# A change to a kernel

A Trainium2 kernel in raw Bass. Each change is traced through the code before it is run; then its result is given, and at the end why.

## The inputs

From the reference program:

~~~python
D_MODEL = 1024
BATCH = 1
SEQ = 256
DEPTH = 1
PLE_DIM = 256
MIX_WIDTH = D_MODEL
GDN_WIDTH = MIX_WIDTH // 2
HGRN_WIDTH = MIX_WIDTH - GDN_WIDTH
HEAD_DIM = 128
GDN_HEADS = GDN_WIDTH // HEAD_DIM
HGRN_HEADS = HGRN_WIDTH // HEAD_DIM
CONV_WIDTH = 4
GDN_CHUNK = 64
HGRN_CHUNK = 16
D_FF = 4 * D_MODEL
EPS = 1e-6
OFF_GDN_QKV = 0
OFF_GDN_Z = OFF_GDN_QKV + 3 * GDN_WIDTH
OFF_GDN_A = OFF_GDN_Z + GDN_WIDTH
OFF_GDN_B = OFF_GDN_A + GDN_HEADS
OFF_HG_F = OFF_GDN_B + GDN_HEADS
OFF_HG_I = OFF_HG_F + HGRN_WIDTH
OFF_HG_Q = OFF_HG_I + HGRN_WIDTH
OFF_HG_G = OFF_HG_Q + HGRN_WIDTH
IN_COLS = OFF_HG_G + HGRN_WIDTH
N_META = 16
D_MIX = D_MODEL
D_SC = D_MIX // 2
D_CF = D_MIX - D_SC
N_GROUPS_SC = 8
N_GROUPS_CF = 8
SC_WIDTH = 3
CF_WIDTH = 31
D_IN = 3 * D_SC + 2 * D_CF
PEER_HEADS = 8
PEER_N_KEYS = 128
PEER_N_EXPERTS = PEER_N_KEYS * PEER_N_KEYS
PEER_D_KEY = 256
PEER_D_HALF = PEER_D_KEY // 2
PEER_TOPK = 16
PEER_CHUNK = 256
_drawn_inputs = setup_inputs
def setup_inputs(seed=0):
    out = dict(first_inputs(seed))
    for name, value in second_inputs(seed + 1).items():
        if name != "x":
            out[name + "_2"] = value
    return out
def setup_inputs(seed=0):
    import zlib
    import numpy as np
    out = dict(_drawn_inputs(seed))
    spreads = {}
    factors = {'gdn_a_log': 3.465,
     'gdn_dt_bias': 7.044,
     'gdn_norm': 3.982,
     'hgrn_norm': 3.323,
     'post_mix_norm': 2.894,
     'pre_mlp_norm': 3.158,
     'post_mlp_norm': 9.367,
     'ple_norm': 17.365,
     'norm_mix_g_2': 3.244,
     'cf_conv_b_2': 10.276,
     'cf_ln_g_2': 26.144,
     'cf_ln_b_2': 25.012,
     'out_norm_g_sc_2': 29.18,
     'out_norm_g_cf_2': 25.795,
     'norm_ffn_g_2': 19.804,
     'final_norm_g_2': 8.018}
    for name, (base, spread) in spreads.items():
        noise = np.random.default_rng([zlib.crc32(name.encode()), seed]).standard_normal(out[name].shape)
        drawn = base * np.exp(spread * noise) if base else spread * noise
        out[name] = __import__('jax').numpy.asarray(drawn.astype(out[name].dtype))
    for name, factor in factors.items():
        out[name] = (out[name] * factor).astype(out[name].dtype)
    return out
~~~

## The kernel

This version passes the check below. Parts that the changes do not touch are left out, as marked.

~~~python
from contextlib import ExitStack
import concourse.bass as bass
from concourse import mybir
F32 = mybir.dt.float32
U32 = mybir.dt.uint32
F32R = mybir.dt.float32r
BF16 = mybir.dt.bfloat16
ALU = mybir.AluOpType
ACT = mybir.ActivationFunctionType
AX_X = mybir.AxisListType.X
P = 128
D = 1024
T = 256
NT = T // P
KD = D // P
HALF = 512
NH = 4
NC = NH * NT
META = 16
FF = 4096
EPS = 1e-6
SC_TAPS, CF_TAPS, GDN_TAPS = 3, 31, 4
# ... lines 23 to 30 left out
S = 2
# ... lines 32 to 38 left out
G_QKV = TILES_FQ
# ... lines 40 to 45 left out
G_GATE = G_PLE + 2
G_IN2 = G_GATE + 8
G_OUT2 = G_IN2 + 20
G_WQ = G_OUT2 + 8
# ... lines 50 to 53 left out
PEER_BODY = 4
G_V = G_PEER + N_KEYS
ROUTED = 56
U_EXP = 44
# ... lines 58 to 63 stand in the diff
_at = 0
for _name, _n in (("pre_mix", 8), ("head_norm", 2), ("pre_mlp", 8), ("mix2", 8), ("ffn2", 8),
                  ("gdn_conv", 12 * GDN_TAPS), ("sc_conv", 4 * SC_TAPS), ("cf_conv", 4 * CF_TAPS),
                  ("cf_b", 4), ("ln_g", 4), ("ln_b", 4), ("on_sc", 4), ("on_cf", 4)):
    COLS[_name] = _at
    _at += _n
NCOLS = _at
C_IDENT, C_ONES, C_TRI, C_LAST = 0, 128, 256, 384
# ... lines 72 to 77 left out
C_NEGHALF = C_IOTA16 + 16
C_EPS = C_NEGHALF + 16
NCONST = C_EPS + 1
def two_stack_kernel(nc, x_in, pT_in, consts_in, cols_in, rows_in, small_in, wab_in, meta_in,
                     stream_in, out):
    ctx = ExitStack()
    with ctx:
        def sb(name, shape, dt=F32):
            return ctx.enter_context(nc.sbuf_tensor(name, shape, dt))
        def sem(name):
            return ctx.enter_context(nc.semaphore(name))
# ... lines 89 to 98 left out
        cols = sb("cols", [P, NCOLS])
# ... lines 100 to 106 left out
        bank = [ctx.enter_context(nc.psum_tensor(f"bank{b}", [P, HALF], F32)) for b in range(8)]
        taken = [0]
        def area(*shape):
            n = 1
            for s in shape:
                n *= s
            a = arena[:, taken[0]:taken[0] + n]
            taken[0] += n
            assert taken[0] <= ARENA, taken[0]
            if len(shape) == 2:
                return a.rearrange("p (a b) -> p a b", a=shape[0])
            if len(shape) == 3:
                return a.rearrange("p (a b c) -> p a b c", a=shape[0], b=shape[1])
            if len(shape) == 4:
                return a.rearrange("p (a b c d) -> p a b c d", a=shape[0], b=shape[1], c=shape[2])
            return a
# ... lines 123 to 162 left out
        for l in range(1, LEVELS):
            at = sum(NC * P >> n for n in range(1, l))
            totals.append(tot[:, at:at + (NC * P >> l)])
# ... lines 166 to 169 left out
        state = arena[:, hg + 2 * D:hg + 2 * D + HALF]
        qs = arena[:, hg + 2 * D + HALF:hg + 3 * D]
# ... lines 172 to 178 left out
        pT = area(2, T)
        pT_hi, pT_lo = split_area("pT", 2, T)
        gsig = area(NT, D)
        hn_meta = area(D)
# ... lines 183 to 198 stand in the diff
        u_free = 84
        taken[0] = max(taken[0], u_free * T)
        scores = area(NT * NHH, N_KEYS)
        scores2 = area(N_KEYS)
# ... lines 203 to 215 left out
        ident = consts[:, C_IDENT:C_IDENT + P]
        ones = consts[:, C_ONES:C_ONES + P]
        iota = consts[:, C_IOTA:C_IOTA + P]
        iota16 = consts[:, C_IOTA16:C_IOTA16 + TOPK]
        neghalf = consts[:, C_NEGHALF:C_NEGHALF + 16]
        eps_col = consts[:, C_EPS:C_EPS + 1]
# ... lines 222 to 249 left out
        def col(name, i):
            return cols[:, COLS[name] + i:COLS[name] + i + 1]
# ... lines 252 to 266 left out
        logs = sb("logs", [P, 32])
        lnk, lnb, gplus, gbeta = (logs[:, 8 * n:8 * n + 8] for n in range(4))
        mstat = sb("mstat", [P, 96])
# ... lines 270 to 273 left out
        rqs = mstat[:, 64:72]
        ssq = [mstat[:, 72:76], mstat[:, 76:80]]
        ms = [mstat[:, 80:82], mstat[:, 82:84]]
# ... lines 277 to 282 stand in the diff
        hi_used = sem("hi_used")
        tiles_done = sem("tiles_done")
        front_in = sem("front_in")
# ... lines 286 to 290 left out
        act_step, dve_step, pool_step = sem("act_step"), sem("dve_step"), sem("pool_step")
# ... lines 292 to 295 left out
        tr_hi, tr_lo = sem("tr_hi"), sem("tr_lo")
# ... lines 297 to 320 left out
        scaled_out, gsig_out = sem("scaled_out"), sem("gsig_out")
        meta_sq, meta_rstd, meta_n, meta_full, meta_out, meta_in_hT = (
            sem("meta_sq"), sem("meta_rstd"), sem("meta_n"), sem("meta_full"), sem("meta_out"), sem("meta_in_hT"))
# ... lines 324 to 331 stand in the diff
            sem("pk_full"), sem("pk_out"), sem("hot1_ready"), sem("hot2_ready"), sem("g_full"), sem("w_out"))
        gel_out, wgt_out, peer_full = sem("gel_out"), sem("wgt_out"), sem("peer_full")
        hot1_eq, late_out = sem("hot1_eq"), sem("late_out")
# ... lines 335 to 341 stand in the diff
            for s in range(R):
                sp_eng.dma_start(ring[:, s, :], stream_in[s]).then_inc(slot_full[s], 16)
            with sp_eng.Fori(1, G_END // R) as i:
                for s in range(R):
                    sp_eng.wait_ge(lo_done, i * R + (s - R + 1))
                    sp_eng.dma_start(ring[:, s, :], stream_in[bass.ds(i * R + s, 1), :, :].rearrange("a p n -> p (a n)"))\
                          .then_inc(slot_full[s], 16)
            for s in range(PAD):
                sp_eng.wait_ge(lo_done, G_END + s - R + 1)
# ... lines 351 to 355 left out
        def _(pe):
            def tile(g):
                pe.wait_ge(hi_done, g + 1)
                return g % S, g + 1
            def product(o, a, b, first, last):
                nc.tensor.matmul(o, a[0], b[0], start=first, stop=False)
                nc.tensor.matmul(o, a[0], b[1], start=False, stop=False)
                return nc.tensor.matmul(o, a[1], b[0], start=False, stop=last)
# ... lines 364 to 367 left out
            def hT_block(n, k):
                pe.wait_ge(tr_lo, KD * n + k + 1)
            def transposes(n):
                src = transposed[n]
# ... lines 372 to 381 left out
            def passes(w, outs, stage_wait=None):
                slot, low = w
                for low_part in (False, True):
                    if low_part:
                        mm.then_inc(hi_used, 1)
                        pe.wait_ge(lo_done, low)
                    for o, x, part, tile_is_lhs, first, last in outs:
                        for xp in ((x[0],) if low_part else x):
                            wp = (w_lo if low_part else w_hi)[:, slot, part]
                            a, b = (wp, xp) if tile_is_lhs else (xp, wp)
                            if stage_wait is not None and not low_part and xp is x[0]:
# ... lines 393 to 395 left out
                mm.then_inc(tiles_done, 1)
                return mm
            def out_block(w, o, cols_of, stage=None):
                blocks = iter(range(KD))
# ... lines 400 to 402 left out
            def row_tile(w, lhs_of, b0, first, last):
                passes(w, [(bank[b0 + 2 * t + c][:, :], lhs_of(t), slice(c * HALF, (c + 1) * HALF), False, first, last)
                           for t in range(NT) for c in range(2)])
            def rows_out(g0, n, lhs, b0=0, stage=None):
                for k in range(n):
                    w = tile(g0 + k)
                    if stage is not None:
                        hT_block(stage, k)
                    row_tile(w, lambda t: lhs(k, t), b0, k == 0, k == n - 1)
# ... lines 412 to 588 left out
            with pe.Fori(0, MLP_ROUNDS) as i:
# ... lines 590 to 594 left out
                for m in range(8):
# ... lines 596 to 598 left out
                    row_tile((s, i * 16 + (G_MLP + 8 + m + 1)),
# ... lines 600 to 603 left out
            rows_out(G_PLE, 2, lambda k, t: (pT_hi[:, k, t * P:(t + 1) * P], pT_lo[:, k, t * P:(t + 1) * P]), 4)
            transposes(3)
            pe.wait_ge(scaled_out, 12)
            rows_out(G_GATE, 8, hT_lhs, 4, stage=3)
            transposes(4)
            pe.wait_ge(meta_in_hT, 1)
            def taken_in2(j):
                if j < 8:
                    pe.wait_ge(gg_out if j % 2 == 0 else u_out, j // 2 + 1)
                else:
                    pe.wait_ge((cg_out, m_out, bg_out)[(j - 8) % 3], (j - 8) // 3 + 1)
            for m in range(20):
                w = tile(G_IN2 + m)
                if m >= 4:
# ... lines 618 to 639 stand in the diff
                if m >= 4:
                    pe.wait_ge(qT_out, m - 3)
                out_block(w, bank[4 + m % 4][:, 0:T], slice(0, T), 5 if m == 0 else None)
            pe.wait_ge(qT_out, NHH)
            for n in range(2):
                slot, low = tile(G_KEYS + n)
                pe.wait_ge(lo_done, low)
                for t in range(NT):
                    for q in range(8):
                        hh, kq = 8 * n + q, slice(q * P, (q + 1) * P)
                        o = bank[4 * t + hh // 4][:, (hh % 4) * P:(hh % 4 + 1) * P]
                        tt = slice(t * P, (t + 1) * P)
# ... lines 652 to 655 left out
                mm.then_inc(tiles_done, 1)
# ... lines 657 to 705 left out
        def _(act):
            steps = [0]
            def link(ins):
                ins.then_inc(act_step, 1)
                steps[0] += 1
                act.wait_ge(act_step, steps[0])
# ... lines 712 to 719 left out
            def his(g0, n):
                for g in range(g0, g0 + n):
                    hi(g + S)
            def halves(buf):
                return [buf[:, t, c * HALF:(c + 1) * HALF] for t in range(NT) for c in range(2)]
            def blocks_out(n):
                for k in range(KD):
                    if k % 2 == 0:
                        act.wait_ge(tr_full, 4 * n + k // 2 + 1)
                    src = bank[k // 2][:, (k % 2) * T:(k % 2 + 1) * T]
# ... lines 730 to 755 left out
            for m in range(8):
                hi(m + S)
                act.wait_ge(tiles_done, m + 1)
                src = bank[4 + m % 4][:, 0:T]
# ... lines 760 to 767 left out
            for m in range(12):
# ... lines 769 to 771 left out
                nc.scalar.activation(conv[:, m, :], bank[4 + (G_QKV + m) % 4][:, 0:T], ACT.Copy,
                                     scale=cols[:, w + 3:w + 4]).then_inc(tap_out, 1)
# ... lines 774 to 811 left out
            for hd in range(NH):
                ins = nc.scalar.activation(tailc[:, hd:hd + 1], bank[1][:, 40 + 2 * hd:41 + 2 * hd], ACT.Exp,
                                           bias=cc(nadj, 2 * hd))
# ... lines 815 to 823 left out
            nc.scalar.activation(attX.rearrange("p h n -> p (h n)"), bank[0][:, :], ACT.Copy).then_inc(attx_out, 1)
# ... lines 825 to 828 left out
            act.wait_ge(tiles_done, G_Z + 4)
# ... lines 830 to 836 left out
            act.wait_ge(tiles_done, G_G + 4)
# ... lines 838 to 841 left out
            for hd in range(NH):
                ins = nc.scalar.activation(ktail[:, hd, :], bank[2][:, hd * P:(hd + 1) * P], ACT.Copy,
                                           scale=cc(tailc, hd))
            ins.then_inc(kt_out, 1)
            for l in range(1, LEVELS):
                for b in range(2):
                    act.wait_ge(t_full, 2 * (l - 1) + b + 1)
                    nc.scalar.activation(quad(tsb, b), bank4(b), ACT.Copy).then_inc(t_out, 1)
                if l <= NT:
                    act.wait_ge(ob_full, 1)
                    nc.scalar.activation(osb[:, l - 1, NH:8, :], bank4(5 + l), ACT.Copy).then_inc(ob_out, 1)
            act.wait_ge(st_full, 1)
            nc.scalar.activation(state, bank[2][:, :], ACT.Copy).then_inc(st_out, 1)
# ... lines 855 to 862 left out
            act.wait_ge(tiles_done, G_OUT + 8)
# ... lines 864 to 867 left out
            with act.Fori(0, MLP_ROUNDS) as i:
                for m in range(8):
                    hi(G_MLP + m + S, i, 16)
                    act.wait_ge(tiles_done, i * 16 + (G_MLP + m + 1))
# ... lines 872 to 876 left out
            nc.scalar.activation(pT_hi[:, :, :], pT, ACT.Copy).then_inc(pT_high, 1)
            his(G_PLE, 2)
            act.wait_ge(mlp_full, 1)
            squares(3, [bank[q][:, :] for q in range(4)])
            act.wait_ge(tiles_done, G_PLE + 2)
            squares(4, [bank[4 + q][:, :] for q in range(4)])
            blocks_out(3)
            his(G_GATE, 8)
            act.wait_ge(tiles_done, G_GATE + 8)
            for t in range(NT):
                for c in range(2):
                    nc.scalar.activation(gsig[:, t, c * HALF:(c + 1) * HALF], bank[4 + 2 * t + c][:, :], ACT.Sigmoid)\
# ... lines 889 to 937 stand in the diff
                his(G_WQ + m, 1)
                act.wait_ge(tiles_done, G_WQ + m + 1)
                nc.scalar.activation(qT_hi[:, m, :], bank[4 + m % 4][:, 0:T], ACT.Copy).then_inc(qT_high, 1)
            his(G_KEYS, 2)
            act.wait_ge(tiles_done, G_KEYS + 2)
            for b in range(8):
                nc.scalar.activation(scores[:, 4 * b:4 * b + 4, :], bank4(b), ACT.Copy)\
                    .then_inc(sc_out, 1)
            def gelu_rounds(first, last):
                with act.Fori(first, last) as i:
                    for j in range(PEER_BODY):
                        g = G_PEER + j
                        hi(g + S, i, PEER_BODY)
                        act.wait_ge(tiles_done, i * PEER_BODY + (g + 1))
# ... lines 952 to 958 left out
            def gelu_split(e, gated):
                hi(G_PEER + e + S)
                act.wait_ge(tiles_done, G_PEER + e + 1)
                src = bank[4 + e % 4]
# ... lines 963 to 969 left out
            def gate_rows(s):
                act.wait_ge(hot1_eq, s + 1)
                for n in range(4):
                    ins = nc.scalar.activation(hot1[:, s % 2, n, :], hot1[:, s % 2, n, :], ACT.Copy,
                                               scale=idxT[:, 2, 4 * s + n:4 * s + n + 1])
# ... lines 975 to 982 left out
            def wgt_high(j, at):
                nc.scalar.activation(wgt_hi[:, j % 2, :], act_all[:, at, :], ACT.Copy).then_inc(wgt_step, 1)
# ... lines 985 to 988 left out
            with act.Fori(0, N_KEYS // PEER_BODY - 1) as i:
                for j in range(PEER_BODY):
                    hi(G_V + j + S, i, PEER_BODY)
                    act.wait_ge(tiles_done, i * PEER_BODY + (G_V + j + 1))
                    nc.scalar.activation(wgt_hi[:, j % 2, :],
                                         act_all[:, bass.ds(i * PEER_BODY + (j + 2), 1), :].rearrange("p a t -> p (a t)"),
                                         ACT.Copy).then_inc(wgt_step, 1)
            for n in range(N_KEYS - PEER_BODY, N_KEYS):
                hi(G_V + n + S)
                if n + 2 < N_KEYS:
                    act.wait_ge(tiles_done, G_V + n + 1)
# ... lines 1000 to 1005 left out
        def _(pool):
            steps = [0]
            def link(ins):
                ins.then_inc(pool_step, 1)
                steps[0] += 1
                pool.wait_ge(pool_step, steps[0])
            def inv_rms(n):
# ... lines 1013 to 1016 left out
                nc.gpsimd.tensor_tensor(rstd[n % 2], ms[n % 2], neghalf[:, 0:NT], ALU.pow).then_inc(rstd_done, 1)
# ... lines 1018 to 1020 left out
            link(nc.gpsimd.tensor_scalar(mss[0:META, 1:2], mss[0:META, 0:1], 1.0 / D, EPS, ALU.mult, ALU.add))
            nc.gpsimd.tensor_tensor(mss[0:META, 2:3], mss[0:META, 1:2], neghalf[0:META, 0:1], ALU.pow)\
# ... lines 1023 to 1030 left out
            nc.gpsimd.tensor_tensor(rqk, rqk, neghalf, ALU.pow).then_inc(rqk_done, 1)
# ... lines 1032 to 1037 left out
                nc.gpsimd.tensor_tensor(levels[l % 2], lmat, over(consts[:, C_MASK + l * P:C_MASK + (l + 1) * P], NC),
                                        ALU.mult).then_inc(lvl_ready, 1)
            pool.wait_ge(hsum_done, 1)
            link(nc.gpsimd.tensor_scalar(hsum, hsum, 1.0 / P, EPS, ALU.mult, ALU.add))
# ... lines 1042 to 1053 stand in the diff
                pool.wait_ge(tiles_done, round_ * PEER_BODY + (g - S + 1))
                nc.gpsimd.tensor_tensor(w_lo[:, g % S, :], ring[:, g % R, :], w_hi[:, g % S, :].bitcast(F32),
                                        ALU.subtract).then_inc(lo_done, 1)
            pool.wait_ge(lo_done, G_PEER + S)
# ... lines 1058 to 1064 left out
        def _(dve):
            steps = [0]
            def link(ins):
                ins.then_inc(dve_step, 1)
                steps[0] += 1
                dve.wait_ge(dve_step, steps[0])
# ... lines 1071 to 1075 left out
            def blocks_out(n):
                for k in range(KD):
                    if k % 2 == 0:
                        dve.wait_ge(tr_hi, KD * n + k + 2)
                    src = bank[k // 2][:, (k % 2) * T:(k % 2 + 1) * T]
                    o = slice(hT_at[n], hT_at[n] + T)
                    nc.vector.scalar_tensor_tensor(hT_lo[:, k, o], src, block_scale(n, k), hT_hi[:, k, o].bitcast(F32),
                                                   ALU.mult, ALU.subtract).then_inc(tr_lo, 1)
            def lo(g, round_=0, per=0):
                dve.wait_ge(hi_done, round_ * per + (g + 1))
                if g >= S:
                    dve.wait_ge(tiles_done, round_ * per + (g - S + 1))
                nc.vector.tensor_tensor(w_lo[:, g % S, :], ring[:, g % R, :], w_hi[:, g % S, :].bitcast(F32),
                                        ALU.subtract).then_inc(lo_done, 1)
            def los(g0, n):
                for g in range(g0, g0 + n):
                    lo(g + S)
# ... lines 1093 to 1101 left out
            def add_rows(src):
                for t in range(NT):
                    nc.vector.tensor_tensor(h[:, t, :], h[:, t, :], src[:, t, :], ALU.add).then_inc(added, 1)
# ... lines 1105 to 1122 left out
            for m in range(12):
                lo(G_QKV + m + S)
                dve.wait_ge(tiles_done, G_QKV + m + 1)
                src = bank[4 + (G_QKV + m) % 4][:, 0:T]
# ... lines 1127 to 1237 left out
            for b in range(2):
                nc.vector.tensor_tensor(quad(yinv, b), over(ident, 4), bank4(b), ALU.subtract).then_inc(xy_ready, 1)
# ... lines 1240 to 1249 left out
            for l in range(1, LEVELS):
                s = 1 << l
                for b in range(2):
# ... lines 1253 to 1256 left out
                    nc.vector.tensor_tensor(x, x, dx, ALU.subtract).then_inc(xy_ready, 1)
# ... lines 1258 to 1299 left out
            dve.sem_inc(mid_out, 2)
            with dve.Fori(0, MLP_ROUNDS) as i:
                for m in range(8):
# ... lines 1303 to 1309 left out
                    nc.vector.tensor_tensor(mid_lo[:, m, :], mid[:, m % 2, :], mid_hi[:, m, :].bitcast(F32),
                                            ALU.subtract).then_inc(mid_out, 1)
# ... lines 1312 to 1314 left out
            nc.vector.tensor_tensor(pT_lo[:, :, :], pT, pT_hi[:, :, :].bitcast(F32), ALU.subtract).then_inc(pT_split, 1)
            los(G_PLE, 2)
            scaled_rows(3, 0, 1, post)
            add_rows(post)
            for t in range(NT):
                dve.wait_ge(added, 3 + t)
                dve.sem_inc(normed_done, 1)
            scaled_rows(4, 4, 2, emb)
            blocks_out(3)
            los(G_GATE, 8)
# ... lines 1325 to 1328 left out
            dve.wait_ge(tiles_done, G_GATE + 8)
            link(nc.vector.tensor_copy(hT_hi[:, :, 0:META], metaT[:, :, :]))
            nc.vector.tensor_tensor(hT_lo[:, :, 0:META], metaT[:, :, :], hT_hi[:, :, 0:META].bitcast(F32), ALU.subtract)\
                .then_inc(meta_in_hT, 1)
            nc.vector.memset(upad[:, :, 0:14], 0.0)
# ... lines 1334 to 1411 stand in the diff
            blocks_out(5)
            for m in range(NHH):
                los(G_WQ + m, 1)
                dve.wait_ge(qT_high, m + 1)
                nc.vector.tensor_tensor(qT_lo[:, m, :], bank[4 + m % 4][:, 0:T], qT_hi[:, m, :].bitcast(F32),
                                        ALU.subtract).then_inc(qT_out, 1)
            los(G_KEYS, 2)
# ... lines 1419 to 1424 left out
            def row(buf, at):
                return buf[:, bass.ds(at, 1), :].rearrange("p a n -> p (a n)")
# ... lines 1427 to 1441 left out
            for t in range(NT):
                for j, (op, arg) in enumerate(((ALU.logical_shift_right, 4), (ALU.bitwise_and, 15))):
# ... lines 1444 to 1446 left out
                    key = idxf[:, t, :, :].rearrange("p (h two) k -> p h two k", two=2)[:, :, j, :]
# ... lines 1448 to 1465 left out
            dve.sem_inc(pk_out, 1)
# ... lines 1467 to 1494 left out
            dve.wait_ge(lo_done, G_V + S)
# ... lines 1496 to 1540 left out
def _layout(np, a):
# ... lines 1542 to 1554 left out
    for at, name in ((G_I, "i"), (G_Z, "z"), (G_G, "g")):
# ... lines 1556 to 1572 left out
    def taps(w):
        return w.reshape(w.shape[0], -1, P).transpose(2, 1, 0).reshape(P, -1)
    cols = np.concatenate([
# ... lines 1576 to 1606 left out
~~~

## The check

Each version is built for the chip and then run in the instruction-level simulator with its race detector on. The run must end, and the outputs must be finite and agree with the reference within bounds. A version can fail by a data race, a semaphore race, a deadlock, NaN or inf, wrong values, a read of memory that it has not written, or a refusal by the build. The simulator fills memory that was never written with NaN and refuses most reads of bytes that still belong to an earlier tile.

## Change 1, to the kernel above

~~~diff
--- before.py
+++ after.py
@@ -58,6 +58,8 @@
 GROUPS = T // 4
 PAIRED = ROUTED + 2
 TAIL = PAIRED + GROUPS
+SHARED = (17, 18)
+PROD = 4
 assert G_PEER % R == 0 and G_MLP % R == 0 and G_END % R == 0 and PEER_BODY % R == 0
 assert ROUTED % PEER_BODY == 0 and U_EXP % PEER_BODY == 0 and TAIL <= N_KEYS
 COLS = {}
@@ -183,16 +185,21 @@
         meta_raw = gsig[:, 0, :]
         meta_junk = gsig[:, 1, :]
         taken[0] = taken_shared
+        UPAD = META + T + 14
         sgate = area(2, META + T)
-        upad = area(NH, META + T + 14)
+        upad = area(2, UPAD)
+        u_bank = [bank[b][:, 0:UPAD] for b in range(NH)]
+        prod = area(PROD, T)
+        pacc = area(2, T)
+        SHARED_AT = (0, CF_TAPS - SHARED[0])
         cfacc = area(NH, T)
         cgs = area(2, META + T)
         mconv = area(2, T + 2)
         scacc = area(NH, T)
-        yT = area(KD, T)
         yT_hi, yT_lo = split_area("yT", KD, T)
         sq2 = area(NH, T)
-        rstd2 = area(2, T)
+        sq_sc = area(NH, T)
+        std = area(T)
         taken[0] = taken_shared
         qT_hi, qT_lo = split_area("qT", NHH, T)
         act_all = arena[:, :].rearrange("p (e t) -> p e t", t=T)
@@ -277,6 +284,8 @@
         rstd = [mstat[:, 84:86], mstat[:, 86:88]]
         mss = mstat[:, 88:92]
         zeros = sb("zeros", [P, P // 2])
+        rms2 = sb("rms2", [P, 8])
+        rms_sc, rms_cf, r_sc, r_cf = (rms2[:, 2 * n:2 * n + 2] for n in range(4))
         slot_full = [sem(f"slot_full{s}") for s in range(R)]
         hi_done = sem("hi_done")
         lo_done = sem("lo_done")
@@ -324,8 +333,10 @@
         gg_out, u_out, cg_out, m_out, bg_out = sem("gg_out"), sem("u_out"), sem("cg_out"), sem("m_out"), sem("bg_out")
         cf_done, mean_full, cen_out, cen_sq, var_full, rs_act = (
             sem("cf_done"), sem("mean_full"), sem("cen_out"), sem("cen_sq"), sem("var_full"), sem("rs_act"))
-        ln_out, ln_silu, y_sq, y_full, yT_out, sc_done = (
-            sem("ln_out"), sem("ln_silu"), sem("y_sq"), sem("y_full"), sem("yT_out"), sem("sc_done"))
+        ln_out, ln_silu, y_sq, sc_sq = sem("ln_out"), sem("ln_silu"), sem("y_sq"), sem("sc_sq")
+        first_tap, prod_out, pool_tap, sc_full, cf_full, rms_out, rms_done, sc_added = (
+            sem("first_tap"), sem("prod_out"), sem("pool_tap"), sem("sc_full"), sem("cf_full"), sem("rms_out"),
+            sem("rms_done"), sem("sc_added"))
         qT_out, sc_out, gate_in, gate_exp, picked_done = (
             sem("qT_out"), sem("sc_out"), sem("gate_in"), sem("gate_exp"), sem("picked_done"))
         pk_full, pk_out, hot1_ready, hot2_ready, g_full, w_out = (
@@ -335,7 +346,6 @@
         wab_split, pT_high, pT_split = sem("wab_split"), sem("pT_high"), sem("pT_split")
         mid_step, wgt_step = sem("mid_step"), sem("wgt_step")
         yT_high, yT_ready, qT_high = sem("yT_high"), sem("yT_ready"), sem("qT_high")
-        Y_AT = [5, 6, 7, 8, 1, 2, 3, 4]
         block = ctx.enter_context(nc.Block())
         @block.sync
         def _(sp_eng):
@@ -618,22 +628,54 @@
                     taken_in2(m - 4)
                 else:
                     pe.wait_ge(gsig_out, 4)
-                off, width = (META, T) if m >= 8 and (m - 8) % 3 == 2 else (0, META + T)
+                off, width = (0, META + T) if m < 8 else (META, T) if (m - 8) % 3 == 2 else (META - 2, T + 2)
                 out_block(w, bank[4 + m % 4][:, 0:width], slice(off, off + width), 4 if m == 0 else None)
-            def column_sums(b, operand):
-                for k in range(NH):
-                    mm = nc.tensor.matmul(bank[b][:, 0:T], ones, operand[:, k, :], start=(k == 0), stop=(k == NH - 1))
+            def column_sums(o, operand, blocks):
+                for b in blocks:
+                    mm = nc.tensor.matmul(o, ones, operand[:, b, :], start=(b == 0), stop=(b == NH - 1))
                 return mm
+            def token_sums(o, operand):
+                for t in range(NT):
+                    for b in range(NH):
+                        mm = nc.tensor.matmul(o[:, t:t + 1], operand[:, b, t * P:(t + 1) * P], ones[:, 0:1],
+                                              start=(b == 0), stop=(b == NH - 1))
+                return mm
+            def out2_tile(k, b0):
+                w = tile(G_OUT2 + k)
+                row_tile(w, lambda t: (yT_hi[:, k, t * P:(t + 1) * P], yT_lo[:, k, t * P:(t + 1) * P]), b0,
+                         k % NH == 0, k % NH == NH - 1)
+            mean, var, sc_ssq, cf_ssq = bank[0][:, 0:T], bank[0][:, T:2 * T], bank[1][:, 0:NT], bank[4][:, 0:NT]
+            for b in range(NH):
+                taken_in2(16 + b)
+            pe.wait_ge(cf_done, 2)
+            column_sums(mean, cfacc, (0, 1))
+            pe.wait_ge(yT_ready, 1)
+            out2_tile(0, 4)
             pe.wait_ge(cf_done, NH)
-            column_sums(0, cfacc).then_inc(mean_full, 1)
+            column_sums(mean, cfacc, (2, 3)).then_inc(mean_full, 1)
+            pe.wait_ge(yT_ready, 2)
+            out2_tile(1, 4)
+            pe.wait_ge(sc_sq, NH)
+            token_sums(sc_ssq, sq_sc).then_inc(sc_full, 1)
+            pe.wait_ge(yT_ready, 3)
+            out2_tile(2, 4)
             pe.wait_ge(cen_sq, NH)
-            column_sums(1, sq2).then_inc(var_full, 1)
+            column_sums(var, sq2, range(NH)).then_inc(var_full, 1)
+            pe.wait_ge(yT_ready, 4)
+            out2_tile(3, 4)
+            pe.wait_ge(rs_act, 1)
+            pe.wait_ge(rms_out, 1)
+            pe.wait_ge(yT_ready, 5)
+            out2_tile(4, 0)
+            pe.wait_ge(yT_ready, 6)
+            out2_tile(5, 0)
+            pe.wait_ge(yT_ready, 7)
+            out2_tile(6, 0)
             pe.wait_ge(y_sq, NH)
-            column_sums(2, sq2).then_inc(y_full, 1)
-            pe.wait_ge(y_sq, 2 * NH)
-            column_sums(3, sq2).then_inc(y_full, 1)
+            pe.wait_ge(sc_added, 1)
+            token_sums(cf_ssq, sq2).then_inc(cf_full, 1)
             pe.wait_ge(yT_ready, KD)
-            rows_out(G_OUT2, 8, lambda k, t: (yT_hi[:, k, t * P:(t + 1) * P], yT_lo[:, k, t * P:(t + 1) * P]), 4)
+            out2_tile(7, 0)
             transposes(5)
             for m in range(NHH):
                 w = tile(G_WQ + m)
@@ -889,49 +931,75 @@
                         .then_inc(gsig_out, 1)
             squares(5, halves(h), 6)
             blocks_out(4)
-            for b in range(NH):
-                his(G_IN2 + 2 * b, 1)
-                act.wait_ge(tiles_done, G_IN2 + 2 * b + 1)
-                if b >= 2:
-                    act.wait_ge(u_out, b - 1)
-                nc.scalar.activation(sgate[:, b % 2, :], bank[4 + (2 * b) % 4][:, 0:META + T], ACT.Sigmoid)\
-                    .then_inc(gg_out, 1)
-                his(G_IN2 + 2 * b + 1, 1)
+            def product(b, k):
+                n = products[0]
+                if n >= PROD:
+                    act.wait_ge(pool_tap, n - PROD + 1)
+                nc.scalar.activation(prod[:, n % PROD, :], upad[:, b, k:k + T], ACT.Copy,
+                                     scale=col("cf_conv", b * CF_TAPS + k)).then_inc(prod_out, 1)
+                products[0] += 1
+            products = [0]
+            for m in range(8):
+                b = m // 2
+                his(G_IN2 + m, 1)
+                if m % 2 == 0:
+                    act.wait_ge(tiles_done, G_IN2 + m + 1)
+                    if b >= 2:
+                        act.wait_ge(u_out, b - 1)
+                    nc.scalar.activation(sgate[:, b % 2, :], bank[4 + m % 4][:, 0:META + T], ACT.Sigmoid).then_inc(gg_out, 1)
+                    if b:
+                        act.wait_ge(u_out, b)
+                        nc.scalar.activation(cfacc[:, b - 1, :], u_bank[b - 1][:, 0:T], ACT.Identity,
+                                             scale=col("cf_conv", (b - 1) * CF_TAPS), bias=col("cf_b", b - 1))\
+                            .then_inc(first_tap, 1)
+                if 2 <= m < 6:
+                    for k in range(SHARED[0] + 4 * (m - 2), min(SHARED[0] + 4 * (m - 1), CF_TAPS)):
+                        product(0, k)
+                if m >= 6:
+                    for k in range(SHARED[1] + 4 * (m - 6), SHARED[1] + 4 * (m - 5)):
+                        product(1, k)
+            act.wait_ge(u_out, NH)
+            nc.scalar.activation(cfacc[:, 3, :], u_bank[3][:, 0:T], ACT.Identity,
+                                 scale=col("cf_conv", 3 * CF_TAPS), bias=col("cf_b", 3)).then_inc(first_tap, 1)
+            for k in range(SHARED[1] + 8, CF_TAPS):
+                product(1, k)
+            def gained(k, acc, gain):
+                nc.scalar.activation(yT_hi[:, k, :], acc[:, k % NH, :], ACT.Copy, scale=col(gain, k % NH))\
+                    .then_inc(yT_high, 1)
             for b in range(NH):
                 m = 8 + 3 * b
                 his(G_IN2 + m, 1)
                 act.wait_ge(tiles_done, G_IN2 + m + 1)
                 if b >= 2:
                     act.wait_ge(m_out, b - 1)
-                nc.scalar.activation(cgs[:, b % 2, :], bank[4 + m % 4][:, 0:META + T], ACT.Copy).then_inc(cg_out, 1)
-                his(G_IN2 + m + 1, 2)
+                nc.scalar.activation(cgs[:, b % 2, 0:T + 2], bank[4 + m % 4][:, 0:T + 2], ACT.Copy).then_inc(cg_out, 1)
+                his(G_IN2 + m + 1, 1)
+                if b:
+                    act.wait_ge(bg_out, b)
+                    gained(b - 1, scacc, "on_sc")
+                    nc.scalar.activation(sq_sc[:, b - 1, :], scacc[:, b - 1, :], ACT.Square).then_inc(sc_sq, 1)
+                his(G_IN2 + m + 2, 1)
+            act.wait_ge(bg_out, NH)
+            gained(3, scacc, "on_sc")
+            nc.scalar.activation(sq_sc[:, 3, :], scacc[:, 3, :], ACT.Square).then_inc(sc_sq, 1)
+            his(G_OUT2, 1)
             for b in range(NH):
                 act.wait_ge(cen_out, b + 1)
                 nc.scalar.activation(sq2[:, b, :], cfacc[:, b, :], ACT.Square).then_inc(cen_sq, 1)
+            his(G_OUT2 + 1, 2)
             act.wait_ge(var_full, 1)
-            nc.scalar.activation(rstd2[:, 0, :], bank[1][:, 0:T], ACT.Sqrt, scale=1.0 / HALF, bias=eps_col)\
-                .then_inc(rs_act, 1)
+            nc.scalar.activation(std, bank[0][:, T:2 * T], ACT.Sqrt, scale=1.0 / HALF, bias=eps_col).then_inc(rs_act, 1)
+            his(G_OUT2 + 3, 1)
             for b in range(NH):
                 act.wait_ge(ln_out, b + 1)
                 nc.scalar.activation(cfacc[:, b, :], cfacc[:, b, :], ACT.Silu, scale=col("ln_g", b),
                                      bias=col("ln_b", b)).then_inc(ln_silu, 1)
-            act.wait_ge(ln_silu, NH)
+            for b in range(NH):
+                act.wait_ge(ln_silu, b + 1)
+                gained(NH + b, cfacc, "on_cf")
             for b in range(NH):
                 nc.scalar.activation(sq2[:, b, :], cfacc[:, b, :], ACT.Square).then_inc(y_sq, 1)
-            act.wait_ge(y_full, 1)
-            act.wait_ge(sc_done, NH)
-            for b in range(NH):
-                nc.scalar.activation(sq2[:, b, :], scacc[:, b, :], ACT.Square).then_inc(y_sq, 1)
-            nc.scalar.activation(rstd2[:, 1, :], bank[2][:, 0:T], ACT.Sqrt, scale=1.0 / HALF, bias=eps_col)\
-                .then_inc(rs_act, 1)
-            act.wait_ge(y_full, 2)
-            act.wait_ge(ln_out, NH)
-            nc.scalar.activation(rstd2[:, 0, :], bank[3][:, 0:T], ACT.Sqrt, scale=1.0 / HALF, bias=eps_col)\
-                .then_inc(rs_act, 1)
-            for k in (4, 5, 6, 7, 0, 1, 2, 3):
-                act.wait_ge(yT_out, Y_AT[k])
-                nc.scalar.activation(yT_hi[:, k, :], yT[:, k, :], ACT.Copy).then_inc(yT_high, 1)
-            his(G_OUT2, 8)
+            his(G_OUT2 + 4, 4)
             squares(6, halves(h), 8)
             blocks_out(5)
             for m in range(NHH):
@@ -1042,12 +1110,34 @@
             nc.gpsimd.tensor_tensor(hr, hsum, neghalf, ALU.pow).then_inc(hr_done, 1)
             for n in range(1, 6):
                 inv_rms(n)
-            pool.wait_ge(lo_done, G_IN2 + 8 + S)
-            for g in range(G_IN2 + 8 + S, G_OUT2 + S):
+            taps = [0]
+            def pool_taps(b, n):
+                for _ in range(n):
+                    at = taps[0]
+                    first = at == SHARED_AT[b]
+                    pool.wait_ge(prod_out, at + 1)
+                    if first:
+                        nc.gpsimd.tensor_copy(pacc[:, b, :], prod[:, at % PROD, :]).then_inc(pool_tap, 1)
+                    else:
+                        pool.wait_ge(pool_tap, at)
+                        nc.gpsimd.tensor_tensor(pacc[:, b, :], pacc[:, b, :], prod[:, at % PROD, :], ALU.add)\
+                            .then_inc(pool_tap, 1)
+                    taps[0] += 1
+            def split(g):
+                pool.wait_ge(lo_done, g)
                 pool.wait_ge(hi_done, g + 1)
                 pool.wait_ge(tiles_done, g - S + 1)
                 nc.gpsimd.tensor_tensor(w_lo[:, g % S, :], ring[:, g % R, :], w_hi[:, g % S, :].bitcast(F32),
                                         ALU.subtract).then_inc(lo_done, 1)
+            pool_taps(0, CF_TAPS - SHARED[0])
+            pool_taps(1, 8)
+            split(G_IN2 + 8 + S)
+            pool_taps(1, CF_TAPS - SHARED[1] - 8)
+            for g in range(G_IN2 + 9 + S, G_OUT2 + S):
+                split(g)
+            for n, rms, r in ((1, rms_sc, r_sc), (2, rms_cf, r_cf)):
+                pool.wait_ge(rms_out, n)
+                nc.gpsimd.tensor_tensor(r, rms, neghalf[:, 0:NT], ALU.pow).then_inc(rms_done, 1)
             inv_rms(6)
             def lo_at(g, round_=0):
                 pool.wait_ge(hi_done, round_ * PEER_BODY + (g + 1))
@@ -1334,78 +1424,144 @@
             dve.wait_ge(added, 6)
             normalise(5, 4)
             blocks_out(4)
+            dve.wait_ge(tr_lo, KD * 5)
             for b in range(NH):
+                nc.vector.memset(u_bank[b][:, 0:14], 0.0)
+            def gate_block(b):
                 m = 2 * b + 1
-                los(G_IN2 + m - 1, 2)
+                src = bank[4 + m % 4][:, 0:META + T]
                 dve.wait_ge(tiles_done, G_IN2 + m + 1)
                 dve.wait_ge(gg_out, b + 1)
-                nc.vector.tensor_tensor(upad[:, b, 14:14 + META + T], bank[4 + m % 4][:, 0:META + T], sgate[:, b % 2, :],
-                                        ALU.mult).then_inc(u_out, 1)
-                dve.wait_ge(u_out, b + 1)
-            def cf_taps(b, first, last):
-                w = COLS["cf_conv"] + b * CF_TAPS
-                for k in range(first, last):
-                    tap = cols[:, w + k:w + k + 1]
-                    if k == 0:
-                        link(nc.vector.tensor_scalar(cfacc[:, b, :], upad[:, b, 0:T], tap, col("cf_b", b),
-                                                     ALU.mult, ALU.add))
-                        continue
-                    ins = nc.vector.scalar_tensor_tensor(cfacc[:, b, :], upad[:, b, k:k + T], tap,
-                                                         cfacc[:, b, :], ALU.mult, ALU.add)
-                    if k < CF_TAPS - 1:
-                        link(ins)
-                    else:
-                        ins.then_inc(cf_done, 1)
+                if b < 2:
+                    nc.vector.tensor_tensor(upad[:, b, 14:UPAD], src, sgate[:, b % 2, :], ALU.mult)
+                nc.vector.tensor_tensor(u_bank[b][:, 14:UPAD], src, sgate[:, b % 2, :], ALU.mult).then_inc(u_out, 1)
+            ends = [SHARED[0], SHARED[1], CF_TAPS, CF_TAPS]
+            next_tap = [1] * NH
+            tap_at = [None] * NH
+            last_block = [None]
+            def tap(b):
+                k = next_tap[b]
+                if k == 1:
+                    dve.wait_ge(first_tap, b + 1)
+                    dve.wait_ge(u_out, b + 1)
+                else:
+                    dve.wait_ge(dve_step, tap_at[b])
+                ins = nc.vector.scalar_tensor_tensor(cfacc[:, b, :], u_bank[b][:, k:k + T],
+                                                     col("cf_conv", b * CF_TAPS + k), cfacc[:, b, :], ALU.mult, ALU.add)
+                next_tap[b] += 1
+                if next_tap[b] == CF_TAPS:
+                    ins.then_inc(cf_done, 1)
+                else:
+                    ins.then_inc(dve_step, 1)
+                    steps[0] += 1
+                    tap_at[b] = steps[0]
+            def taps(n, blocks):
+                for _ in range(n):
+                    open_ = [b for b in blocks if next_tap[b] < ends[b]]
+                    if not open_:
+                        return
+                    b = max(open_, key=lambda b: (b != last_block[0], ends[b] - next_tap[b]))
+                    tap(b)
+                    last_block[0] = b
+            def merge(b):
+                assert next_tap[b] == ends[b]
+                dve.wait_ge(dve_step, tap_at[b])
+                dve.wait_ge(pool_tap, SHARED_AT[b] + CF_TAPS - SHARED[b])
+                nc.vector.tensor_tensor(cfacc[:, b, :], cfacc[:, b, :], pacc[:, b, :], ALU.add).then_inc(cf_done, 1)
+            def low_part(k, acc, gain):
+                dve.wait_ge(yT_high, k + 1)
+                nc.vector.scalar_tensor_tensor(yT_lo[:, k, :], acc[:, k % NH, :], col(gain, k % NH),
+                                               yT_hi[:, k, :].bitcast(F32), ALU.mult, ALU.subtract).then_inc(yT_ready, 1)
+            los(G_IN2, 2)
+            gate_block(0)
+            los(G_IN2 + 2, 1)
+            taps(4, (0,))
+            los(G_IN2 + 3, 1)
+            gate_block(1)
+            taps(4, (0,))
+            los(G_IN2 + 4, 1)
+            taps(4, (0, 1))
+            los(G_IN2 + 5, 1)
+            gate_block(2)
+            taps(4, (0, 1))
+            los(G_IN2 + 6, 1)
+            taps(4, (0, 1, 2))
+            los(G_IN2 + 7, 1)
+            gate_block(3)
             for b in range(NH):
                 m = 8 + 3 * b
-                cf_taps(b, 0, 10)
+                taps(6, range(NH))
                 dve.wait_ge(tiles_done, G_IN2 + m + 2)
                 dve.wait_ge(cg_out, b + 1)
-                lead = META - 2
-                nc.vector.tensor_tensor(mconv[:, b % 2, :], bank[4 + (m + 1) % 4][:, lead:META + T],
-                                        cgs[:, b % 2, lead:META + T], ALU.mult).then_inc(m_out, 1)
-                cf_taps(b, 10, 20)
+                nc.vector.tensor_tensor(mconv[:, b % 2, :], bank[4 + (m + 1) % 4][:, 0:T + 2], cgs[:, b % 2, 0:T + 2],
+                                        ALU.mult).then_inc(m_out, 1)
+                taps(3, range(NH))
+                w = COLS["sc_conv"] + b * SC_TAPS
                 dve.wait_ge(m_out, b + 1)
-                w = COLS["sc_conv"] + b * SC_TAPS
-                link(nc.vector.tensor_scalar(scacc[:, b, :], mconv[:, b % 2, 0:T], cols[:, w:w + 1], None, ALU.mult))
+                nc.vector.tensor_scalar(scacc[:, b, :], mconv[:, b % 2, 0:T], cols[:, w:w + 1], None, ALU.mult)\
+                    .then_inc(dve_step, 1)
+                steps[0] += 1
                 for k in range(1, SC_TAPS):
-                    link(nc.vector.scalar_tensor_tensor(scacc[:, b, :], mconv[:, b % 2, k:k + T],
-                                                        cols[:, w + k:w + k + 1], scacc[:, b, :], ALU.mult, ALU.add))
+                    done = steps[0]
+                    taps(2, range(NH))
+                    dve.wait_ge(dve_step, done)
+                    nc.vector.scalar_tensor_tensor(scacc[:, b, :], mconv[:, b % 2, k:k + T], cols[:, w + k:w + k + 1],
+                                                   scacc[:, b, :], ALU.mult, ALU.add).then_inc(dve_step, 1)
+                    steps[0] += 1
+                done = steps[0]
+                if b:
+                    low_part(b - 1, scacc, "on_sc")
+                taps(3, range(NH))
+                dve.wait_ge(dve_step, done)
                 dve.wait_ge(tiles_done, G_IN2 + m + 3)
                 nc.vector.tensor_tensor(scacc[:, b, :], scacc[:, b, :], bank[4 + (m + 2) % 4][:, 0:T], ALU.mult)\
                     .then_inc(bg_out, 1)
-                cf_taps(b, 20, CF_TAPS)
-            dve.wait_ge(cf_done, NH)
+                if b == 1:
+                    taps(2 * (ends[0] - next_tap[0]), (0, 3))
+                    merge(0)
+                if b == 2:
+                    taps(2 * (ends[1] - next_tap[1]), (1, 2))
+                    merge(1)
+            taps(2 * CF_TAPS, range(NH))
+            low_part(3, scacc, "on_sc")
+            dve.wait_ge(lo_done, G_OUT2 + S)
+            los(G_OUT2, 1)
             dve.wait_ge(mean_full, 1)
             for b in range(NH):
                 nc.vector.scalar_tensor_tensor(cfacc[:, b, :], bank[0][:, 0:T], -1.0 / HALF, cfacc[:, b, :],
                                                ALU.mult, ALU.add).then_inc(cen_out, 1)
+            los(G_OUT2 + 1, 1)
+            dve.wait_ge(sc_full, 1)
+            nc.vector.tensor_scalar(rms_sc, bank[1][:, 0:NT], 1.0 / HALF, EPS, ALU.mult, ALU.add).then_inc(rms_out, 1)
+            los(G_OUT2 + 2, 1)
             dve.wait_ge(rs_act, 1)
-            link(nc.vector.reciprocal(rstd2[:, 0, :], rstd2[:, 0, :]))
+            dve.wait_ge(cen_sq, NH)
             dve.wait_ge(cen_out, NH)
-            dve.wait_ge(cen_sq, NH)
             for b in range(NH):
-                nc.vector.tensor_tensor(cfacc[:, b, :], cfacc[:, b, :], rstd2[:, 0, :], ALU.mult).then_inc(ln_out, 1)
-            dve.wait_ge(bg_out, NH)
-            dve.sem_inc(sc_done, NH)
-            for j, (acc, gain, at) in enumerate(((cfacc, "on_cf", 4), (scacc, "on_sc", 0))):
-                r = rstd2[:, 1 - j, :]
-                dve.wait_ge(rs_act, 2 + j)
-                link(nc.vector.reciprocal(r, r))
-                for b in range(NH):
-                    nc.vector.scalar_tensor_tensor(yT[:, at + b, :], acc[:, b, :], col(gain, b), r, ALU.mult, ALU.mult)\
-                        .then_inc(yT_out, 1)
-                for b in range(NH):
-                    dve.wait_ge(yT_high, NH * j + b + 1)
-                    nc.vector.tensor_tensor(yT_lo[:, at + b, :], yT[:, at + b, :], yT_hi[:, at + b, :].bitcast(F32),
-                                            ALU.subtract).then_inc(yT_ready, 1)
-            dve.wait_ge(lo_done, G_OUT2 + S)
-            los(G_OUT2, 8)
+                nc.vector.tensor_tensor(cfacc[:, b, :], cfacc[:, b, :], std, ALU.mult).then_inc(ln_out, 1)
+            los(G_OUT2 + 3, 1)
+            for b in range(NH):
+                low_part(NH + b, cfacc, "on_cf")
+            def add_part(r, b0):
+                for t in range(NT):
+                    for c in range(2):
+                        o = slice(c * HALF, (c + 1) * HALF)
+                        ins = nc.vector.scalar_tensor_tensor(h[:, t, o], bank[b0 + 2 * t + c][:, :], r[:, t:t + 1],
+                                                             h[:, t, o], ALU.mult, ALU.add)
+                    yield ins
+            dve.wait_ge(rms_done, 1)
+            dve.wait_ge(tiles_done, G_OUT2 + NH)
+            for ins in add_part(r_sc, 4):
+                pass
+            ins.then_inc(sc_added, 1)
+            los(G_OUT2 + 4, 3)
+            dve.wait_ge(cf_full, 1)
+            nc.vector.tensor_scalar(rms_cf, bank[4][:, 0:NT], 1.0 / HALF, EPS, ALU.mult, ALU.add).then_inc(rms_out, 1)
+            los(G_OUT2 + 7, 1)
             dve.wait_ge(tiles_done, G_OUT2 + 8)
-            for t in range(NT):
-                for c in range(2):
-                    o = slice(c * HALF, (c + 1) * HALF)
-                    ins = nc.vector.tensor_tensor(h[:, t, o], h[:, t, o], bank[4 + 2 * t + c][:, :], ALU.add)
+            dve.wait_ge(rms_done, 2)
+            dve.wait_ge(sc_added, 1)
+            for ins in add_part(r_cf, 0):
                 ins.then_inc(added, 1)
             dve.wait_ge(added, 8)
             normalise(6, 5)
~~~

### Trace

1. Hunks in order.
- Constants: `SHARED = (17, 18)`, `PROD = 4`.
- Arena: `upad` shrinks to two blocks; `u_bank` puts the padded gate product in banks 0-3. `prod`, `pacc`, `sq_sc`, `std` appear; `yT`, `rstd2` go.
- `rms2` is a new [P, 8] tensor holding four two-column views.
- Semaphores: `first_tap`, `prod_out`, `pool_tap`, `sc_full`, `cf_full`, `rms_out`, `rms_done`, `sc_added`, `sc_sq` come; `y_full`, `yT_out`, `sc_done` go, with `Y_AT`.
- PE: narrower IN2 blocks; `column_sums` split by block; `token_sums`; `out2_tile` into banks 4-7, then 0-3.
- ACT: first taps, tap products through the `prod` ring, gains into `yT_hi`, squares, `std`.
- Pool: `pool_taps`, `split`, two `pow` calls.
- DVE: interleaved taps, `merge`, `low_part`, the layer norm, `add_part`.

2. Shapes. `UPAD` = 16 + 256 + 14 = 286 fp32, 1144 bytes, inside a 2 KiB bank. The short-conv blocks other than those with `(m - 8) % 3 == 2` have `off` = 14 and `width` = 258, which agrees with `cgs[:, b % 2, 0:T + 2]` and the two 258-wide `mconv` rows. `upad[:, b, 14:UPAD]` is 272 wide, equal to `META + T`. Pool's new lines touch only `pacc`, `prod`, `rms2`, `neghalf` and the weight buffers, all SBUF, so the Trainium skill's PSUM page, which bars GpSimd from PSUM, is respected.

3. Are banks 0-3 free when `u_bank` is cleared? DVE waits `tr_lo` at 40 after `blocks_out(4)`; each DVE low part follows the ACT high part through `tr_hi`. Both readers of the transposed blocks have therefore finished before the memsets.

4. Is the u data ready for ACT? `gate_block(0)` writes `upad` first, then `u_bank[0]` with `.then_inc(u_out, 1)`. ACT waits `u_out` at 1 in trip m=2 before its first tap and block-0 products, and at 2 in m=4, before the block-1 products of m=6. VectorE is stated to be a strict FIFO, and its next operation is held behind the pipeline drain, so the `upad` write precedes that increment.

5. The `prod` ring, counted by n. Block 0 has k = 17..30, 14 products, n = 0..13: trips m=2, 3, 4 make four each (17-20, 21-24, 25-28), and m=5 makes two (29, 30). Block 1 has k = 18..30, 13 products, n = 14..26: m=6 makes 18-21 (n=14..17), m=7 makes 22-25 (n=18..21), and `for k in range(SHARED[1] + 8, CF_TAPS)` makes 26-30 (n=22..26). `SHARED_AT[1]` = 31 - 17 = 14 agrees. Each product from n=4 on waits `pool_tap` at n - 3.

6. First ring trips: n=0..3 wait for nothing; n=4 waits for `pool_tap` 1. Pool's tap index 0 waits `prod_out` 1 and copies, raising `pool_tap` to 1. Pool then runs `pool_taps(0, 14)` with no other wait but `prod_out` and its own `pool_tap`. Block 0 drains. Middle: n=18 waits 15, and Pool's `pool_taps(1, 8)` covers indices 14..21, raising `pool_tap` to 22.

7. Last trips. After 22 taps Pool's next line is `split(G_IN2 + 8 + S)`; the remaining `pool_taps(1, CF_TAPS - SHARED[1] - 8)`, five taps, come after it. ACT's waits are n=22: 19, n=23: 20, n=24: 21, n=25: 22, n=26: 23. The fifth product needs one tap more than Pool has made. Does `split` finish without ACT passing n=26?

8. `split(g)` waits `hi_done` at g + 1, here G_IN2 + 9 + S = G_IN2 + 11. The printed ACT helper is `his(g0, n)`, which calls `hi(g + S)`. Trip m=7 ran `his(G_IN2 + 7, 1)`, i.e. `hi(G_IN2 + 9)`; by the indexing of `pe.wait_ge(hi_done, g + 1)` that leaves `hi_done` at G_IN2 + 10. The missing increment is from `his(G_IN2 + 8, 1)`, first statement of ACT's b=0 trip in the next loop, and it stands after all five products in ACT program order. The body of `hi` is left out, but every printed use pairs one call with one tile.

9. Can anything else raise `pool_tap` to 23? Only the two `.then_inc(pool_tap, 1)` lines in `pool_taps` do, both on Pool, which is stopped in `split`. ACT is a strict FIFO, so `hi(G_IN2 + 10)` cannot overtake the waiting n=26 product. ACT waits on tap index 22, which frees slot 22 % 4 = 2 for n=26; Pool waits on ACT's high part. The cycle closes on every schedule.

10. Is that point reached? DVE's `los(G_IN2 + 7, 1)` needs `hi_done` G_IN2 + 10, already issued ahead of the m=7 products, and `gate_block(3)` needs `gg_out` 4 from m=6. So ACT passes `act.wait_ge(u_out, NH)` and reaches the five products. `split`'s `pool.wait_ge(lo_done, g)` is met by DVE's eight splits. DVE then stops at `cg_out` 1, which ACT never raises, and PE runs dry behind it.

11. Remaining places. Bank 0: `mean` is begun after `cf_done` 2; `var` starts after `cen_sq` 4, when DVE has centred every block, and `out2_tile(4, 0)` waits `rs_act` and `rms_out`. Bank 4: `cf_ssq` follows `sc_added`. These orders hold.

12. The layer norm. Formerly `rstd2[:, 0, :]` passed through `nc.vector.reciprocal` before the multiply. Now ACT writes `std` as the Sqrt of the variance, and DVE does `tensor_tensor(cfacc[:, b, :], cfacc[:, b, :], std, ALU.mult)`. No printed line inverts `std`. The activations are multiplied by the deviation instead of divided by it, and the later RMS scaling cannot undo that through the Silu with `ln_b`. This is a second fault, of values, later in the program.

13. Weighing: the ring of four slots with five products left against a `split` that needs the following `his` is a certain stop, and it comes before the layer norm executes. The wrong multiply would show only in a run that ends. The forecast is a deadlock among ACT, Pool and then DVE and PE.

Verdict before the run: it deadlocks (chance of passing: 2 in 100).

### Result

The version deadlocked.

~~~text
DeadlockException: Deadlock detected!
simulate(): machine quiescent with 18 timeline(s) still parked — deadlock:
  core 0 I-11114: parked on SemWait { wait: SyncWait { sync_type: semaphore, id: 105, ant_name: Some("lo_done"), wait_mode: sem_ge_reg, wait_value: None, wait_reg: Some("SP_tmp_73") }, receive_overhead_ns: 0 }
  core 0 I-2334: parked on SemWait { wait: SyncWait { sync_type: semaphore, id: 104, ant_name: Some("hi_done"), wait_mode: sem_ge_imm, wait_value: Some(125), wait_reg: None }, receive_overhead_ns: 12 }
  core 0 I-6769: parked on SemWait { wait: SyncWait { sync_type: semaphore, id: 210, ant_name: Some("pool_tap"), wait_mode: sem_ge_imm, wait_value: Some(23), wait_reg: None }, receive_overhead_ns: 8 }
  core 0 I-8257: parked on SemWait { wait: SyncWait { sync_type: semaphore, id: 104, ant_name: Some("hi_done"), wait_mode: sem_ge_imm, wait_value: Some(125), wait_reg: None }, receive_overhead_ns: 8 }
  core 0 I-9429: parked on SemWait { wait: SyncWait { sync_type: semaphore, id: 195, ant_name: Some("cg_out"), wait_mode: sem_ge_imm, wait_value: Some(1), wait_reg: None }, receive_overhead_ns: 7 }
[cut]
~~~

## Trying a fix

Steps 7 to 9 hold: ACT is parked on `pool_tap` 23, its n=26 product, and a `hi_done` 125 wait is Pool's `split`; DVE shows `cg_out` 1. The message is cut. Pool must finish its taps before splitting. Step 12's uninverted `std` also needs its reciprocal.

~~~diff
--- before.py
+++ after.py
@@ -1131,8 +1131,6 @@
                                         ALU.subtract).then_inc(lo_done, 1)
             pool_taps(0, CF_TAPS - SHARED[0])
-            pool_taps(1, 8)
-            split(G_IN2 + 8 + S)
-            pool_taps(1, CF_TAPS - SHARED[1] - 8)
-            for g in range(G_IN2 + 9 + S, G_OUT2 + S):
+            pool_taps(1, CF_TAPS - SHARED[1])
+            for g in range(G_IN2 + 8 + S, G_OUT2 + S):
                 split(g)
             for n, rms, r in ((1, rms_sc, r_sc), (2, rms_cf, r_cf)):
@@ -1536,4 +1534,5 @@
             los(G_OUT2 + 2, 1)
             dve.wait_ge(rs_act, 1)
+            link(nc.vector.reciprocal(std, std))
             dve.wait_ge(cen_sq, NH)
             dve.wait_ge(cen_out, NH)
~~~

All 13 block-1 taps now precede any wait of Pool on ACT's later high parts, so `pool_tap` reaches 27 and the ring drains. The splits keep their order. The reciprocal runs in place after `rs_act`, and `link` orders it before the four multiplies, restoring the norm without more space. The remaining risk is a race or value fault in the later interleaved taps and the later bank reuse, which the stop kept from running. Chance of passing: 82 in 100.

The patched version passed the check.

The pass confirms that the ring drains once Pool finishes its taps before `split`; the patched version was not run on a chip. The patch cures the fault by breaking the cycle. The try's "Pool must finish its taps before splitting" is stricter than the cycle needs: nine block-1 taps ahead of the first split would raise `pool_tap` to 23, the count that product n=26 waits for (not run). It gives up the first split's place between block-1 taps, and adds one DVE `reciprocal` with a `link` wait. No run tested either hunk alone, so the pass does not by itself prove that the old multiply by `std` would fail.

## Why change 1 failed

The rule is that a ring's producer may not wait for a consumer which first needs a signal that the producer posts only later in its own order. It comes from the code's wait counts and the Trainium skill's strict FIFO for ScalarE. The skill's hang page lists unsatisfiable semaphore waits as a cause of hangs, so a chip would stop too (not run).

Before the change no tap products went from ACT to Pool, so ACT's `his` calls never waited on Pool's taps. The layer norm took `nc.vector.reciprocal` of the deviation before its multiply.

The trace in hindsight. The forecast of a deadlock was right, and steps 7 to 9 decided it.

Step 4 claims support it lacks: "held behind the pipeline drain, so the `upad` write precedes that increment". The skill calls that drain a start-to-start gap, not a data-visibility fence.

Step 8 relied on the left-out body of `hi`; the result bears its count out. Step 12's second fault is real in the code, and the deadlock hid it.

To carry over. When a small ring's producer gains work on an in-order engine, compare the count of each of the producer's ring waits with what the consumer can reach before its next unrelated wait. Where the count is out of reach, check that the increment for that unrelated wait does not come after the ring wait in the producer's program order.
